# A change to a kernel

A Trainium2 kernel in raw Bass. Each change is traced through the code before it is run; then its result is given, and at the end why.

## The inputs

From the reference program:

~~~python
D_MODEL = 1024
BATCH = 1
SEQ = 256
DEPTH = 2
EPS = 1e-6
GLA_HEADS = 4
GLA_DK = 128
GLA_DV = 256
GLA_GATE_RANK = 16
GLA_GATE_TAU = 16.0
GLA_CHUNK = 64
GLA_PROJ = GLA_HEADS * (2 * GLA_DK + 2 * GLA_DV) + GLA_GATE_RANK
SWA_HEADS = 16
SWA_KV_HEADS = 4
SWA_GROUP = SWA_HEADS // SWA_KV_HEADS
SWA_HEAD_DIM = 64
SWA_WINDOW = 128
SWA_BLOCK = 128
ROT_DIM = SWA_HEAD_DIM // 4
ROPE_THETA = 500000.0
PEER_HEADS = 8
PEER_N_KEYS = 128
PEER_EXPERTS = PEER_N_KEYS * PEER_N_KEYS
PEER_TOPK = 16
PEER_QDIM = 256
PEER_BLOCK = 128
CHUNK = 64
Q_BLOCK = 128
D_FF = 4 * D_MODEL
A_HEADS = 4
A_DQK = 128
A_DV = D_MODEL // A_HEADS
B_HEADS = 8
B_NOPE = 128
B_ROPE = 64
B_VDIM = D_MODEL // B_HEADS
B_QLORA = 384
B_KVLORA = 256
ROPE_THETA_2 = 10000.0
N_A = DEPTH // 2
N_B = DEPTH - N_A
A_PROJ = A_HEADS * (2 * A_DQK + A_DV) + D_MODEL + 2 * A_HEADS
_drawn_inputs = setup_inputs
def setup_inputs(seed=0):
    out = dict(first_inputs(seed))
    for name, value in second_inputs(seed + 1).items():
        if name != "x":
            out[name + "_2"] = value
    return out
def setup_inputs(seed=0):
    import zlib
    import numpy as np
    out = dict(_drawn_inputs(seed))
    spreads = {}
    factors = {'norm_g': 3.314,
     'gla_b_g2': 4.359,
     'gla_norm_g': 7.062,
     'kv_mod_b': 6.407,
     'kv_norm_g': 8.0,
     'swa_sinks': 8.0,
     'mod_b_2': 2.682,
     'norm_g_2': 3.094,
     'a_head_norm_2': 8.0,
     'b_q_norm_2': 8.0,
     'kv_mod_b_2': 8.0,
     'kv_norm_2': 8.0,
     'kv_lora_norm_2': 8.0}
    for name, (base, spread) in spreads.items():
        noise = np.random.default_rng([zlib.crc32(name.encode()), seed]).standard_normal(out[name].shape)
        drawn = base * np.exp(spread * noise) if base else spread * noise
        out[name] = __import__('jax').numpy.asarray(drawn.astype(out[name].dtype))
    for name, factor in factors.items():
        out[name] = (out[name] * factor).astype(out[name].dtype)
    return out
~~~

## The kernel

This version passes the check below. Parts that the changes do not touch are left out, as marked.

~~~python
from contextlib import ExitStack
import numpy as np
import concourse.bass as bass
from concourse import mybir
from concourse.alu_op_type import AluOpType as ALU
ACT = mybir.ActivationFunctionType
AX = mybir.AxisListType.X
F32 = mybir.dt.float32
I32 = mybir.dt.int32
U32 = mybir.dt.uint32
F32R = mybir.dt.float32r
BF16 = mybir.dt.bfloat16
P = 128
D = 1024
DC = D // P
SEQ = 256
NT = SEQ // P
EPS = 1e-6
SLAB = 2048
# ... lines 20 to 22 left out
H_GLA, DV = 4, 256
GATE_TAU = 16.0
CHUNK = 64
SWA_H, SWA_KV, SWA_D = 16, 4, 64
# ... lines 27 to 29 left out
LORA_Q, LORA_KV, NOPE, ROPE, MLA_H = 384, 256, 128, 64, 8
FF = 4096
ROT1, ROT2 = 8, 32
PLAN = [("gla_qk", 4), ("gla_v", 4), ("gla_og", 4), ("gla_out", 4),
        ("peer_q0", 8), ("u0", 64), ("v0", 64),
        ("kv", 2), ("swa_q", 4), ("swa_out", 4),
        ("peer_q1", 8), ("u1", 64), ("v1", 64),
        ("ml_qk", 4), ("ml_v", 4), ("ml_o", 4), ("ml_out", 4), ("ffn1_0", 16), ("ffn2_0", 16),
        ("qa", 2), ("dkv", 2), ("qb_nope", 2), ("qb_rope", 1), ("ukv_k", 1), ("ukv_v", 1),
# ... lines 39 to 83 left out
for _name, _n in [("sinks", 16), ("gates_b", 8), ("inv", ROT1 + ROT2), ("gla_norm", DV), ("head_norm", D)]:
# ... lines 85 to 89 left out
TWO_PI_B = float(np.float32(round((TWO_PI - TWO_PI_A) * 2**21) / 2**21))
TWO_PI_C = float(np.float32(TWO_PI - TWO_PI_A - TWO_PI_B))
def build(nc, io, marks):
    new_marks = {}
    with ExitStack() as ctx:
# ... lines 95 to 118 left out
        after = sb("after", [P, 2 * P])
# ... lines 120 to 123 left out
        ps = ctx.enter_context(nc.psum_tensor("ps", [P, 8, BANK], F32))
# ... lines 125 to 138 left out
        class Area:
            def __init__(self, buf, at=0):
                self.buf, self.at = buf, at
            def take(self, *shape):
                n = int(np.prod(shape))
# ... lines 144 to 156 left out
        row = common.take(D)
# ... lines 158 to 190 left out
            def step(self, mark=None):
                self.n += 1
                if mark:
                    new_marks[mark] = (self.key, self.n)
                return 1
            def wait_ge(self, semaphore, value):
                if self.seen.get(id(semaphore), 0) < value:
                    self.seen[id(semaphore)] = value
                    self.eng.wait_ge(semaphore, value)
        def when(mark):
            key, value = marks.get(mark, ("V", 1))
            return sems[key], value
        def slab_done(s, mark=None):
# ... lines 204 to 211 left out
        gla_ng = G0.take(DV)
# ... lines 213 to 217 left out
        def load_inputs_sync(sp):
# ... lines 219 to 226 left out
            sp.dma_start(gla_ng, io["rows"][0, ROWS["gla_norm"]:ROWS["gla_norm"] + DV].partition_broadcast(P)).then_inc(inputs_landed, 16)
# ... lines 228 to 253 left out
        def first_mod_store(v, strips, bank):
            v.wait_ge(*when(f"first_strip{strips[1]}.sum"))
            for n, s in enumerate(strips):
# ... lines 257 to 259 left out
        def strip_sum_tensor(acc, bank, at=0):
# ... lines 261 to 264 left out
        def first_mod_tensor(t, strips, bank):
            for mark in free[bank]:
                t.wait_ge(*when(mark))
            for n, s in enumerate(strips):
# ... lines 269 to 330 left out
        def side_sums_tensor(t, stage, bank):
            for mark in free[bank]:
                t.wait_ge(*when(mark))
            for m, s in enumerate(SIDE_STRIPS[stage]):
# ... lines 335 to 337 left out
        def side_stores_vector(v, stage, bank):
            v.wait_ge(*when(f"side_sum{SIDE_STRIPS[stage][-1]}"))
            for m, s in enumerate(SIDE_STRIPS[stage]):
# ... lines 341 to 368 left out
        free = {b: [] for b in range(8)}
        def junk(n, size):
            return xn.rearrange("p a b -> p (a b)")[:, n * size:(n + 1) * size]
        def stats_scalar(a, name, after, src=None, n=D, parts=NT):
# ... lines 373 to 409 left out
        def turn_tensor(t, name, src, ready, bank=0, chunks=DC):
# ... lines 411 to 440 left out
        def gemm_T(t, name, weights, blocks, chunks, src, ready, bank=0, nbanks=4):
            per = min(blocks, 4 if chunks == 3 else SLAB // (chunks * P))
            for b in range(blocks):
                s = START[weights] + b // per
                w = slab(t, s) if b % per == 0 else ring[:, s % RING, :]
                bk = bank + (b // 2) % nbanks
                if b % 2 == 0:
                    for mark in free[bk]:
                        t.wait_ge(*when(mark))
                for c in range(chunks):
                    for mark in ready(c):
                        t.wait_ge(*when(mark))
                    at = (b % per) * chunks * P + c * P
                    ins = nc.tensor.matmul(ps[:, bk, (b % 2) * SEQ:(b % 2 + 1) * SEQ], w[:, at:at + P], src[:, c, :],
                                           start=(c == 0), stop=(c == chunks - 1))
                if b % per == per - 1:
# ... lines 457 to 459 left out
                if b % 2:
                    free[bk] = [f"{name}.out{b // 2}"]
        def gemm_M(t, name, weights, chunks, per, width, src, ready, bank=0):
# ... lines 463 to 467 left out
            for c in range(chunks):
                s = START[weights] + c // per
                w = slab(t, s) if c % per == 0 else ring[:, s % RING, :]
                for mark in ready(c):
                    t.wait_ge(*when(mark))
                for nb in range(nbs):
                    n = min(BANK, width - nb * BANK)
                    at = (c % per) * width + nb * BANK
# ... lines 476 to 484 left out
                elif c % per == per - 1:
                    ins.then_inc(slab_used, slab_done(s))
        def residual_vector(v, name, ready, bank=0, scale=None, returned=0):
# ... lines 488 to 503 left out
        def constants_gpsimd(g):
# ... lines 505 to 519 left out
            nc.gpsimd.memset(blockm[0:CHUNK, P + CHUNK:], NEG).then_inc(gpsimd_steps, g.step())
# ... lines 521 to 523 left out
            nc.gpsimd.memset(gmask_f[0:CHUNK, CHUNK:P], 0.0).then_inc(gpsimd_steps, g.step("constants"))
# ... lines 525 to 569 left out
        q = S1.take(H_GLA, SEQ)
        k = S1.take(H_GLA, SEQ)
        b_ = S1.take(H_GLA, SEQ)
        e_pos = S1.take(H_GLA, SEQ)
        e_neg = S1.take(H_GLA, SEQ)
        e_dec = S1.take(H_GLA, SEQ)
        kd = S1.take(NT, H_GLA, P)
        q_own = S1.take(H_GLA, NT, 2, P)
        sc_T = S1.take(NT, H_GLA, P)
        state = S1.take(3, H_GLA, DV)
# ... lines 580 to 583 left out
        v_, og = (small[:, n * NT * D:(n + 1) * NT * D].rearrange("p (a b) -> p a b", a=NT) for n in range(2))
        b_flat = b_.rearrange("p a b -> p (a b)")
        NCH = SEQ // CHUNK
        def gla_tensor(t):
            gemm_T(t, "gla_qk", "gla_qk", 8, DC, hT, lambda c: [f"n1.T{c}"])
            for mark in free[4]:
                t.wait_ge(*when(mark))
            for c in range(DC):
                ins = nc.tensor.matmul(ps[0:16, 4, 0:SEQ], gla_wgl[:, c, :], hT[:, c, :], start=(c == 0), stop=(c == DC - 1))
            ins.then_inc(tensor_steps, t.step("gl.full"))
            gemm_z(t)
            gemm_M(t, "gla_v", "gla_v", DC, 2, D, hT, lambda c: [], bank=0)
            first_mod_tensor(t, (2, 3), 7)
            for i in range(NT):
                for mark in free[4 + i]:
                    t.wait_ge(*when(mark))
                t.wait_ge(*when("gla.kd_T"))
                for h in range(H_GLA):
                    ins = nc.tensor.transpose(ps[:, 4 + i, h * P:(h + 1) * P], kdT[:, h, i * P:(i + 1) * P], ident[:, :])
                ins.then_inc(tensor_steps, t.step(f"gla.kd_turned{i}"))
                free[4 + i] = [f"gla.kd{i}"]
            for i in range(NT):
                for mark in free[6 + i]:
                    t.wait_ge(*when(mark))
                t.wait_ge(*when("gla.kt"))
                for h in range(H_GLA):
                    ins = nc.tensor.matmul(ps[:, 6 + i, h * P:(h + 1) * P], kt[:, h, i * P:(i + 1) * P],
                                           q[:, h, i * P:(i + 1) * P], start=True, stop=True)
                ins.then_inc(tensor_steps, t.step(f"gla.scores{i}"))
# ... lines 613 to 634 stand in the diff
                for g in range(2):
                    bk = (0 if i == 0 else 2) + g
                    for mark in free[bk]:
                        t.wait_ge(*when(mark))
                    for h in (2 * g, 2 * g + 1):
                        o = ps[:, bk, (h % 2) * DV:(h % 2 + 1) * DV]
                        srcs = [n for n in (2 * i, 2 * i + 1) if n > 0]
                        nc.tensor.matmul(o, sc_T[:, i, h, :], v_[:, i, h * DV:(h + 1) * DV], start=True, stop=False)
                        for n in srcs:
                            t.wait_ge(*when(f"gla.state{n - 1}"))
                            ins = nc.tensor.matmul(o, q_own[:, h, i, n % 2, :], state[:, n - 1, h, :],
                                                   start=False, stop=(n == srcs[-1]))
                    ins.then_inc(tensor_steps, t.step(f"gla.o{i}{g}"))
                    free[bk] = [f"gla.oc{i}{g}"]
            turn_tensor(t, "gla.on", lambda i, c: o_[:, i, c * P:(c + 1) * P], lambda i, c: [f"gla.gated{i}"], bank=4)
            row_from_col(t, "g1_0", None, 0, "T")
            gemm_M(t, "gla_out", "gla_out", DC, 2, D, yT, lambda c: [f"gla.on.T{c}"], bank=0)
        kdT, kt = e_dec, k
        def gemm_z(t):
            t.wait_ge(*when("glT"))
            for h in range(H_GLA):
                for mark in free[5 + h // 2]:
                    t.wait_ge(*when(mark))
                ins = nc.tensor.matmul(ps[:, 5 + h // 2, (h % 2) * SEQ:(h % 2 + 1) * SEQ],
                                       gla_wg2[0:16, h * P:(h + 1) * P], glT[0:16, :], start=True, stop=True)
                if h % 2:
                    ins.then_inc(tensor_steps, t.step(f"z.full{h // 2}"))
            free[5], free[6] = ["gla.z"], ["gla.z"]
            free[4] = ["glT"]
        def gla_scalar(a):
# ... lines 665 to 677 left out
            for g in range(4):
                a.wait_ge(*when(f"gla_v.full{g}"))
                nc.scalar.activation(v_[:, g % 2, (g // 2) * BANK:(g // 2 + 1) * BANK], ps[:, g, :], ACT.Copy) \
                    .then_inc(scalar_steps, a.step(f"gla_v.out{g}"))
# ... lines 682 to 688 left out
            for i in range(NT):
                a.wait_ge(*when(f"gla.kd_turned{i}"))
                nc.scalar.activation(kd[:, i, :, :].rearrange("p a b -> p (a b)"), ps[:, 4 + i, :], ACT.Copy) \
                    .then_inc(scalar_steps, a.step(f"gla.kd{i}"))
# ... lines 693 to 696 left out
            for i in range(NT):
                for g in range(2):
                    bk = 2 * i + g
                    a.wait_ge(*when(f"gla.o{i}{g}"))
                    for h in (2 * g, 2 * g + 1):
                        nc.scalar.activation(junk(4 * i + h, DV), ps[:, bk, (h % 2) * DV:(h % 2 + 1) * DV], ACT.Square,
                                             accum_out=stat[:, 4 * i + h:4 * i + h + 1]) \
                            .then_inc(scalar_steps, a.step("gla.r.ss"))
                    nc.scalar.activation(o_[:, i, g * BANK:(g + 1) * BANK], ps[:, bk, :], ACT.Copy) \
                        .then_inc(scalar_steps, a.step(f"gla.oc{i}{g}"))
            std_scalar(a, "gla.r", 8)
        def gla_vector(v):
            for h in range(H_GLA):
# ... lines 710 to 724 left out
            nc.vector.memset(restart.rearrange("p (n c) -> p n c", c=CHUNK)[:, :, 0:1], 0.0) \
# ... lines 726 to 730 left out
            b4 = b_flat.rearrange("p (n c) -> p n c", c=CHUNK)
            nc.vector.tensor_tensor(restart.rearrange("p (n c) -> p n c", c=CHUNK),
                                    b4[:, :, CHUNK - 1:CHUNK].to_broadcast([P, H_GLA * NCH, CHUNK]), b4,
# ... lines 734 to 741 left out
            nc.vector.tensor_tensor(kf, kf, en, ALU.mult).then_inc(vector_steps, v.step("gla.kt"))
# ... lines 743 to 745 left out
            for n in range(2):
                for i in range(NT):
                    nc.vector.tensor_copy(q_own[:, :, i, n, n * CHUNK:(n + 1) * CHUNK],
                                          q[:, :, i * P + n * CHUNK:i * P + (n + 1) * CHUNK]) \
                        .then_inc(vector_steps, v.step("gla.q_own"))
            first_mod_store(v, (2, 3), 7)
            for i in range(NT):
# ... lines 753 to 756 left out
                nc.vector.copy_predicated(st, gmask_f.bitcast(U32).unsqueeze(1).to_broadcast([P, H_GLA, P]),
                                          ps[:, 6 + i, :].rearrange("p (a b) -> p a b", a=H_GLA)) \
# ... lines 759 to 761 left out
            for n in range(NCH - 1):
                bk = 4 + 2 * (n % 2)
                v.wait_ge(*when(f"gla.kv{n}"))
                for h in range(H_GLA):
                    src = ps[:, bk + h // 2, (h % 2) * DV:(h % 2 + 1) * DV]
                    if n == 0:
                        ins = nc.vector.tensor_copy(state[:, 0, h, :], src)
                    else:
                        at = (n + 1) * CHUNK - 1
                        ins = nc.vector.scalar_tensor_tensor(out=state[:, n, h, :], in0=state[:, n - 1, h, :],
                                                             scalar=e_pos[:, h, at:at + 1], in1=src,
                                                             op0=ALU.mult, op1=ALU.add)
                    ins.then_inc(vector_steps, v.step(f"gla.state{n}"))
                v.wait_ge(vector_steps, v.n)
            v.wait_ge(*when("gla_og.out3"))
            nc.vector.tensor_tensor(og.rearrange("p a (h e) -> p (a h) e", e=DV),
                                    og.rearrange("p a (h e) -> p (a h) e", e=DV),
                                    gla_ng.unsqueeze(1).to_broadcast([P, NT * H_GLA, DV]), ALU.mult) \
                .then_inc(vector_steps, v.step())
            rstd_vector(v, "gla.r", DV, 8)
            for i in range(NT):
                v.wait_ge(*when(f"gla.oc{i}0"))
                v.wait_ge(*when(f"gla.oc{i}1"))
                for h in range(H_GLA):
                    cut = slice(h * DV, (h + 1) * DV)
# ... lines 787 to 815 left out
        def take_bf16(*shape):
            n = int(np.prod(shape))
# ... lines 818 to 826 left out
        def split_gemm_T(t, name, weights, blocks, hi, lo, nbanks=4):
            for b in range(blocks):
                tile = TILE0[weights] + b
                bk = (b // 2) % nbanks
                out = ps[:, bk, (b % 2) * SEQ:(b % 2 + 1) * SEQ]
                if b % 2 == 0:
                    for mark in free[bk]:
                        t.wait_ge(*when(mark))
                t.eng.wait_ge(hi_made, tile + 1)
                for part, src in (("hi", hi), ("lo", lo)):
# ... lines 837 to 847 left out
                if b % 2:
                    new_marks[f"{name}.full{b // 2}"] = ("L", 2 + tile + 1)
                    free[bk] = [f"{name}.out{b // 2}"]
        def peer_score_tensor(t, l):
            split_gemm_T(t, f"pq{l}", f"peer_q{l}", 2 * PEER_H, hT_hi, hT_lo)
            for i in range(NT):
                for g in range(2 * PEER_H):
                    bk = 4 + (4 * i + g // 4) % 4
                    if g % 4 == 0:
                        for mark in free[bk]:
                            t.wait_ge(*when(mark))
                        t.wait_ge(*when(f"pq{l}.out{min(7, 2 * (g // 4) + 1)}"))
                    ins = nc.tensor.matmul(ps[:, bk, (g % 4) * KEYS:(g % 4 + 1) * KEYS], peer_qT[:, g, i * P:(i + 1) * P],
                                           subk[:, l, g % 2, :], start=True, stop=True)
                    if g % 4 == 3:
                        ins.then_inc(tensor_steps, t.step(f"sc{l}.full{i}{g // 4}"))
                        free[bk] = [f"sc{l}.out{i}{g // 4}"]
# ... lines 865 to 903 left out
        def split_hi_scalar(a, name, i, j, e, per=4):
# ... lines 905 to 907 left out
            if name in ("v0", "v1"):
                a.eng.wait_ge(lo_free, i * (2 * per) + (tile + 1))
                nc.scalar.activation(gate_hi[:, e, :], at(gate, i, 2 * per * SEQ, (2 * j + e) * SEQ, SEQ), ACT.Copy)
            a.eng.wait_ge(slab_landed[slot][e], i * (8 * per) + 16 * (s // RING + 1))
            a.eng.wait_ge(hi_free, i * (2 * per) + (tile + 1))
# ... lines 913 to 960 left out
            def step(i, first=False):
                for j in range(8):
                    for e in range(2):
                        split_hi_scalar(a, f"u{l}", i, j, e, 8)
                    if j:
                        drain(i, j - 1)
                    elif not first:
                        drain(i - 1, 7)
                    if j == 4 and isinstance(i, int) and i == 3:
                        a.wait_ge(*when(f"chosen{l}"))
                        w = e_sel[:, 2, :, :].rearrange("p a b -> p (a b)")
                        nc.scalar.activation(w, w, ACT.Exp).then_inc(scalar_steps, a.step(f"weights{l}.exp"))
# ... lines 973 to 990 left out
        def peer_choose_vector(v, l):
            for c in range(DC):
                v.wait_ge(*when(f"pq{l}.hi{c}"))
                nc.vector.tensor_tensor(hT_lo[:, c, :], hT[:, c, :], hT_hi[:, c, :].bitcast(F32), ALU.subtract) \
                    .then_inc(vector_steps, v.step(f"pq{l}.lo{c}"))
            for i in range(NT):
# ... lines 997 to 1012 left out
                for part, (op, n) in enumerate(((ALU.logical_shift_right, 4), (ALU.bitwise_and, 15))):
# ... lines 1014 to 1017 left out
                    for hh in range(2):
                        cut = slice(hh * 64, hh * 64 + 64)
# ... lines 1020 to 1025 left out
                        ids = top_if.rearrange("p (h q) k -> p h q k", q=2)[:, 4 * hh:4 * hh + 4, part, :]
# ... lines 1027 to 1079 left out
        def routes_group_vector(v, p, i, j, first):
# ... lines 1081 to 1083 left out
            def pairs(ap):
# ... lines 1085 to 1094 left out
            equal = pairs(hot_r[r][0])
            nc.vector.tensor_tensor(equal, of_key((p % 2) * HALF, HALF), of_token(0, HALF),
                                    ALU.is_equal).then_inc(hot_equal, 1)
            nc.vector.tensor_tensor(pairs(hot_c[r]), of_key(0, KEYS), of_token(1, KEYS),
                                    ALU.is_equal).then_inc(hot_cols, 1)
            v.eng.wait_ge(hot_equal, i * 8 + (p * GROUPS + j + 1))
            for m in reversed(range(W_PARTS)):
                ins = nc.vector.tensor_tensor(pairs(hot_r[r][m]), equal, of_token(2 + m, HALF), ALU.mult)
# ... lines 1103 to 1167 left out
        def peer_out_tensor(t, l):
            t.eng.wait_ge(u_drained, (l + 1) * 68)
            for b in range(4):
                for n in range(4):
                    nc.tensor.matmul(ps[:, b, n * P:(n + 1) * P], zeros[:, :], zeros[:, :], start=(n == 0), stop=True,
                                     skip_group_check=True)
            first_tile = TILE0[f"v{l}"]
            before = LOOP_STRIPS * DC * l
            def body(i, routes, strip):
                for j in range(8):
# ... lines 1178 to 1181 left out
                    for e in range(2):
                        tile = first_tile + 2 * j + e
                        t.eng.wait_ge(hi_made, i * 16 + (tile + 1))
                        for w, g in ((split_hi, gate_hi), (split_hi, gate_lo), (split_lo, gate_hi)):
# ... lines 1186 to 1189 left out
                            for n in range(NT):
                                for nb in range(2):
                                    ins = nc.tensor.matmul(ps[:, 2 * nb + n, :], g[:, e, n * P:(n + 1) * P],
                                                           w[:, e, nb * BANK:(nb + 1) * BANK],
                                                           start=False, stop=True, skip_group_check=True)
# ... lines 1195 to 1221 left out
        def double_norm_vector(v, name, gain, sc, sh, gain2, sc2, sh2, dst2):
# ... lines 1223 to 1230 left out
            turned_vector(v, name, dst2, lambda c: scale_c2[:, c:c + 1], lambda c: modc[:, PLACE[sh2], c:c + 1], out=f"{name}.kv")
            turned_vector(v, name, hT, lambda c: scale_c[:, c:c + 1], lambda c: modc[:, PLACE[sh], c:c + 1])
        def rope_vector(v, buf, i, half, off, tmp):
            heads = buf.shape[1]
            x1, x2 = buf[:, :, 0:half], buf[:, :, half:2 * half]
            s, c = (trig[:, n, i, off:off + half].unsqueeze(1).to_broadcast([P, heads, half]) for n in range(2))
            t4 = [tmp[:, n * heads * half:(n + 1) * heads * half].rearrange("p (h d) -> p h d", h=heads)
# ... lines 1238 to 1241 left out
            v.wait_ge(vector_steps, v.n)
            nc.vector.tensor_tensor(x1, t4[0], t4[1], ALU.subtract).then_inc(vector_steps, v.step())
            nc.vector.tensor_tensor(x2, t4[2], t4[3], ALU.add).then_inc(vector_steps, v.step())
        def copy_scalar(a, name, dsts, bank, func=ACT.Copy, width=BANK):
            for n, dst in enumerate(dsts):
                a.wait_ge(*when(f"{name}.full{n}"))
                nc.scalar.activation(dst, ps[:, bank(n), 0:width], func) \
                    .then_inc(scalar_steps, a.step(f"{name}.out{n}"))
        def token_tiles(buf, width=D):
            return [buf[:, n % 2, (n // 2) * BANK:min(width, (n // 2 + 1) * BANK)]
                    for n in range(2 * ((width + BANK - 1) // BANK))]
        class Attention:
            def __init__(self, name, heads, area):
                self.name, self.heads, self.dv = name, heads, D // heads
                self.per = [4, 2]
                self.groups = [heads // p for p in self.per]
                self.prob = [area.take(heads, P), area.take(heads, 2 * P)]
                self.probT = [area.take(heads, P), area.take(heads, 2 * P)]
                self.st = area.take(2, 6, 16)
                self.bank, n = {}, 0
                for i in range(NT):
                    for g in range(self.groups[i]):
                        self.bank["s", i, g] = n % 8
                        n += 1
                for i in range(NT):
                    for g in range(self.groups[i]):
                        self.bank["t", i, g] = n % 8
                        n += 1
# ... lines 1270 to 1275 stand in the diff
            for i in range(NT):
                for g in range(at_.groups[i]):
# ... lines 1278 to 1289 stand in the diff
            nm = at_.name
            for i in range(NT):
                for g in range(at_.groups[i]):
                    bk = at_.bank["t", i, g]
                    for mark in free[bk]:
                        t.wait_ge(*when(mark))
                    t.wait_ge(*when(f"{nm}.p{i}.{g}"))
                    flat = at_.prob[i].rearrange("p h k -> p (h k)")
                    for n in range(4):
                        ins = nc.tensor.transpose(ps[:, bk, n * P:(n + 1) * P],
                                                  flat[:, (4 * g + n) * P:(4 * g + n + 1) * P], ident[:, :])
                    ins.then_inc(tensor_steps, t.step(f"{nm}.t{i}.{g}"))
                    free[bk] = [f"{nm}.tc{i}.{g}"]
                hb = at_.heads // 2
                for b in range(2):
                    bk = at_.bank["o", i, b]
                    for mark in free[bk]:
                        t.wait_ge(*when(mark))
                    for h in range(b * hb, (b + 1) * hb):
                        t.wait_ge(*when(f"{nm}.tc{i}.{h // at_.per[i]}"))
                        for kt in range(i + 1):
                            ins = nc.tensor.matmul(ps[:, bk, (h - b * hb) * at_.dv:(h - b * hb + 1) * at_.dv],
                                                   at_.probT[i][:, h, kt * P:(kt + 1) * P], values(kt, h),
                                                   start=(kt == 0), stop=(kt == i))
                    ins.then_inc(tensor_steps, t.step(f"{nm}.o{i}.{b}"))
                    free[bk] = [f"{nm}.oc{i}.{b}"]
        MX, NM, DEN, RD, EX = range(5)
        def softmax_vector(v, at_, dst, scale, mask, sinks=None):
            nm, H = at_.name, at_.heads
            for i in range(NT):
                for g in range(at_.groups[i]):
                    v.wait_ge(*when(f"{nm}.s{i}.{g}"))
                    hs = slice(at_.per[i] * g, at_.per[i] * (g + 1))
                    n = (i + 1) * P
                    nc.vector.scalar_tensor_tensor(
                        out=at_.prob[i][:, hs, :],
                        in0=ps[:, at_.bank["s", i, g], :].rearrange("p (h k) -> p h k", k=n), scalar=scale,
                        in1=mask(i).unsqueeze(1).to_broadcast([P, at_.per[i], n]), op0=ALU.mult, op1=ALU.add) \
# ... lines 1328 to 1353 left out
        def softmax_scalar(a, at_, sinks=False):
            nm, H = at_.name, at_.heads
            for i in range(NT):
                st = at_.st[:, i]
                a.wait_ge(*when(f"{nm}.nm{i}"))
                for h in range(H):
                    nc.scalar.activation(at_.prob[i][:, h, :], at_.prob[i][:, h, :], ACT.Exp,
                                         bias=st[:, NM, h:h + 1], accum_out=st[:, DEN, h:h + 1]) \
                        .then_inc(scalar_steps, a.step(f"{nm}.p{i}.{h // at_.per[i]}"))
# ... lines 1363 to 1372 left out
        def attended_vector(v, at_, dst, i):
            nm, hb = at_.name, at_.heads // 2
# ... lines 1375 to 1395 left out
        def swa_tensor(t):
            norm_tensor(t, "n1_1")
            gemm_M(t, "kv", "kv", DC, 4, BANK, kvT, lambda c: [f"n1_1.kv.T{c}"], bank=4)
# ... lines 1399 to 1402 left out
            def products(h, i, kt):
                lo = SWA_D * (h // 4 % 2)
                own = kt if i else 0
                return [(qT_s[lo:lo + SWA_D, 4 * (h // 8) + h % 4, i * P:(i + 1) * P],
                         kT_s[lo:lo + SWA_D, h // 8, own * P:(own + 1) * P])]
            scores_tensor(t, swa, products, ["swa_k.T1", "swa_qt.T7"])
            values_tensor(t, swa, lambda kt, h: kv_s[:, kt, 256 + SWA_D * (h // 4):256 + SWA_D * (h // 4 + 1)])
# ... lines 1410 to 1413 left out
        def swa_scalar(a):
            norm_scalar(a, "n1_1", ["peer0.res.x"])
            copy_scalar(a, "kv", token_tiles(kv_s, BANK), lambda n: 4 + n)
            copy_scalar(a, "swa_q", token_tiles(q_s), lambda n: n)
            softmax_scalar(a, swa, sinks=True)
        def swa_vector(v):
            double_norm_vector(v, "n1_1", col("norm1", 2), MOD1[1] + SC1, MOD1[1] + SH1,
                               col("kvn1"), KVMOD1 + 1, KVMOD1, kvT)
            for i in range(NT):
                v.wait_ge(*when(f"kv.out{i}"))
# ... lines 1424 to 1457 left out
        def post_scalar(a, name, bank=0):
# ... lines 1459 to 1465 left out
        def post_vector(v, name, gain, g, row_bank, bank=0):
# ... lines 1467 to 1480 left out
        ml_q = L.take(H_GLA, SEQ)
        ml_k = L.take(H_GLA, SEQ)
# ... lines 1483 to 1486 left out
        ml_diag = L.take(NT, H_GLA, P)
        ml_g = L.take(NT, 8)
        ml_lf = L.take(NT, H_GLA)
        ml_F = L.take(NT, H_GLA)
        ml_r = L.take(NT, H_GLA)
        ml_t = L.take(NT, H_GLA)
        mls = Attention("ml", H_GLA, L)
        assert L.at <= KEYS * SEQ
        def mlstm_tensor(t):
# ... lines 1496 to 1526 left out
            scores_tensor(t, mls, lambda h, i, kt: [(ml_q[:, h, i * P:(i + 1) * P], ml_k[:, h, kt * P:(kt + 1) * P])],
                          ["ml_qk.out3"])
            t.wait_ge(*when("ml_v.out3"))
            values_tensor(t, mls, lambda kt, h: ml_v[:, kt, h * DV:(h + 1) * DV])
# ... lines 1531 to 1534 left out
        def mlstm_scalar(a):
# ... lines 1536 to 1549 left out
            for i in range(NT):
                for h in range(H_GLA):
# ... lines 1552 to 1556 left out
            for i in range(NT):
                a.wait_ge(*when(f"ml.oc{i}.1"))
                for h in range(H_GLA):
                    nc.scalar.activation(junk(4 * i + h, DV), ml_h[:, i, h * DV:(h + 1) * DV], ACT.Square,
# ... lines 1561 to 1564 left out
        def mlstm_vector(v):
# ... lines 1566 to 1583 left out
            nc.vector.tensor_tensor(ml_diag.rearrange("p a b c -> p (a b) c"),
                                    ident[:, :].unsqueeze(1).to_broadcast([P, NT * H_GLA, P]),
                                    ml_r.rearrange("p a b -> p (a b)").unsqueeze(2)
                                    .to_broadcast([P, NT * H_GLA, P]), ALU.mult) \
                .then_inc(vector_steps, v.step("ml.diag"))
            for i in range(NT):
                for kt in range(i + 1):
                    v.wait_ge(*when(f"ml.rows{kt}"))
                    mask = after[:, P:2 * P] if kt == i else after[:, 0:P]
                    nc.vector.tensor_tensor(mls.prob[i][:, :, kt * P:(kt + 1) * P],
                                            ps[:, 6 + kt, :].rearrange("p (a b) -> p a b", a=H_GLA),
                                            mask.unsqueeze(1).to_broadcast([P, H_GLA, P]), ALU.add) \
# ... lines 1596 to 1607 left out
            for i in range(NT):
                st = mls.st[:, i]
                v.wait_ge(*when(f"ml.e{i}"))
                for g in range(mls.groups[i]):
                    v.wait_ge(*when(f"ml.s{i}.{g}"))
                    hs = slice(mls.per[i] * g, mls.per[i] * (g + 1))
# ... lines 1614 to 1640 left out
            rstd_vector(v, "ml.r2", DV, 8)
            for i in range(NT):
                for h in range(H_GLA):
                    cut = slice(h * DV, (h + 1) * DV)
# ... lines 1645 to 1656 left out
        def mlp_tensor(t, l):
# ... lines 1658 to 1661 left out
            for c in range(DC):
                t.wait_ge(*when(f"m2_{l}.hi{c}"))
                t.wait_ge(*when(f"m2_{l}.lo{c}"))
# ... lines 1665 to 1689 left out
            def step(i, first):
                for j in range(4):
                    t.eng.wait_ge(hid_made, i * 4 + (l * 16 + j + 1))
                    for e in range(2):
                        tile = TILE0[f"ffn2_{l}"] + 2 * j + e
                        c0 = 2 * j + e
                        t.eng.wait_ge(hi_made, i * 8 + (tile + 1))
                        for w, h in ((split_hi, hid_hi), (split_hi, hid_lo), (split_lo, hid_hi)):
                            if w is split_lo:
                                t.eng.wait_ge(lo_made, i * 8 + (tile + 1))
                            for nb in range(2):
                                for n in range(NT):
                                    src = h[:, 8 * i + c0, n * P:(n + 1) * P]
                                    ins = nc.tensor.matmul(ps[:, 4 + 2 * nb + n, :], src,
                                                           w[:, e, nb * BANK:(nb + 1) * BANK],
                                                           start=(first and c0 == 0 and h is hid_hi and w is split_hi),
                                                           stop=True, skip_group_check=True)
                                    if w is split_lo and nb == 0 and n == 0:
                                        ins.then_inc(hi_free, 1)
                        ins.then_inc(lo_free, 1)
# ... lines 1710 to 1726 left out
            def step(i):
                for j in range(4):
                    for e in range(2):
                        split_hi_scalar(a, f"ffn1_{l}", i, j, e)
                    if j:
                        drain(i, j - 1)
                    else:
                        drain(i - 1, 3)
# ... lines 1735 to 1756 left out
        def mlp_vector(v, l):
# ... lines 1758 to 1760 left out
            for c in range(DC):
                v.wait_ge(*when(f"m2_{l}.hi{c}"))
                nc.vector.tensor_tensor(mlp_lo[:, c, :], hT[:, c, :], mlp_hi[:, c, :].bitcast(F32), ALU.subtract) \
                    .then_inc(vector_steps, v.step(f"m2_{l}.lo{c}"))
# ... lines 1765 to 1767 left out
            with v.eng.Fori(0, MLP_STEPS) as i:
                for j in range(4):
                    h = hid[:, j, :]
                    hi, lo = (part[:, bass.ds(i * 8 + 2 * j, 2), :].rearrange("p a b -> p (a b)")
# ... lines 1772 to 1777 left out
                    nc.vector.tensor_tensor(lo, h, hi.bitcast(F32), ALU.subtract).then_inc(hid_made, 1)
            v.seen.clear()
            post_rest_vector(v, f"f2_{l}", 0, bank=4)
        M_ = Area(gate, LAYER)
        kvT2 = M_.take(DC, SEQ)
        qa = M_.take(NT, LORA_Q)
        ckv = M_.take(NT, LORA_KV + ROPE)
        qaT = M_.take(3, SEQ)
        ckvT = M_.take(2, SEQ)
        qnT = M_.take(MLA_H, SEQ)
        knT = M_.take(MLA_H, SEQ)
        q_r = M_.take(NT, MLA_H * ROPE)
        k_r = M_.take(NT, 2 * ROPE)
        qrT = M_.take(4, SEQ)
        krT = M_.take(1, SEQ)
        v_m = M_.take(NT, D)
        tmp_m = M_.take(4 * MLA_H * ROT2)
        o_m = kvT2.rearrange("p a b -> p (a b)").rearrange("p (a b) -> p a b", a=NT)
        mla = Attention("mla", MLA_H, M_)
        assert M_.at <= KEYS * SEQ
        def mla_tensor(t):
            norm_tensor(t, "m1_1")
            gemm_M(t, "qa", "qa", DC, 4, LORA_Q, hT, lambda c: [f"m1_1.T{c}"], bank=4)
            gemm_M(t, "dkv", "dkv", DC, 4, LORA_KV + ROPE, kvT2, lambda c: [], bank=6)
            turn_tensor(t, "qat", lambda i, c: qa[:, i, c * P:(c + 1) * P], lambda i, c: ["mla.qa"], bank=0, chunks=3)
            turn_tensor(t, "ckvt", lambda i, c: ckv[:, i, c * P:(c + 1) * P], lambda i, c: ["mla.qa"], bank=2, chunks=2)
            gemm_T(t, "qn", "qb_nope", MLA_H, 3, qaT, lambda c: [f"qat.T{c}"], bank=4)
            gemm_M(t, "qr", "qb_rope", 3, 3, BANK, qaT, lambda c: [], bank=0)
            gemm_T(t, "kn", "ukv_k", MLA_H, 2, ckvT, lambda c: [f"ckvt.T{c}"], bank=4)
            gemm_M(t, "vm", "ukv_v", 2, 2, D, ckvT, lambda c: [], bank=0)
# ... lines 1808 to 1816 stand in the diff
            turned_out_tensor(t, "mla_turn", o_m, lambda i, c: f"mla.oc{i}.{c // 4}")
            post_tensor(t, "mla_out", 4)
            gemm_M(t, "mla_out", "mla_out", DC, 2, D, yT, lambda c: [f"mla_turn.T{c}"], bank=0)
            side_sums_tensor(t, "mla", 7)
        def mla_scalar(a):
            norm_scalar(a, "m1_1", ["f2_0.x"])
            copy_scalar(a, "qa", [qa[:, i, :] for i in range(NT)], lambda n: 4 + n, width=LORA_Q)
            copy_scalar(a, "dkv", [ckv[:, i, :] for i in range(NT)], lambda n: 6 + n, width=LORA_KV + ROPE)
            a.wait_ge(scalar_steps, a.n)
            for i in range(NT):
                nc.scalar.activation(junk(2 * i, BANK)[:, 0:LORA_Q], qa[:, i, :], ACT.Square,
                                     accum_out=stat[:, i:i + 1]).then_inc(scalar_steps, a.step("mla.ss"))
                nc.scalar.activation(junk(2 * i + 1, BANK)[:, 0:LORA_KV], ckv[:, i, 0:LORA_KV], ACT.Square,
                                     accum_out=stat[:, 2 + i:3 + i]).then_inc(scalar_steps, a.step("mla.ss"))
            std_scalar(a, "mla", 4)
            pair = [slice(2 * g, 2 * g + 2) for g in range(4)]
            copy_scalar(a, "qn", [qnT[:, c, :].rearrange("p a b -> p (a b)") for c in pair], lambda n: 4 + n)
            copy_scalar(a, "qr", [q_r[:, i, :] for i in range(NT)], lambda n: n)
            copy_scalar(a, "kn", [knT[:, c, :].rearrange("p a b -> p (a b)") for c in pair], lambda n: 4 + n)
            copy_scalar(a, "vm", token_tiles(v_m), lambda n: n)
            softmax_scalar(a, mla)
            post_scalar(a, "mla_out")
        def mla_vector(v):
            double_norm_vector(v, "m1_1", col("norm2", 4), MOD2[1] + SC1, MOD2[1] + SH1,
                               col("kvn2"), KVMOD2 + 1, KVMOD2, kvT2)
            side_chunks_vector(v, "mla", 0, 10)
            v.wait_ge(*when("mla.ss"))
            for cut, n in (((0, 2), LORA_Q), ((2, 4), LORA_KV)):
                nc.vector.tensor_scalar(stat[:, 16 + cut[0]:16 + cut[1]], stat[:, cut[0]:cut[1]], 1.0 / n, EPS,
# ... lines 1846 to 1859 left out
            for i in range(NT):
                nc.vector.tensor_copy(k_r[:, i, :].rearrange("p (a b) -> p a b", a=2),
                                      ckv[:, i, LORA_KV:].unsqueeze(1).to_broadcast([P, 2, ROPE])) \
                    .then_inc(vector_steps, v.step())
            side_chunks_vector(v, "mla", 10, 14)
            for i in range(NT):
                v.wait_ge(*when(f"qr.out{i}"))
                rope_vector(v, q_r[:, i, :].rearrange("p (h d) -> p h d", d=ROPE), i, ROT2, ROT1, tmp_m)
            v.wait_ge(vector_steps, v.n)
            nc.vector.tensor_copy(stat[:, 63:64], stat[:, 63:64]).then_inc(vector_steps, v.step("mla.rot"))
            turned_vector(v, "krt", krT, bank=4, chunks=1)
            turned_vector(v, "qrt", qrT, bank=5, chunks=4)
            softmax_vector(v, mla, o_m, float(NOPE + ROPE) ** -0.5,
# ... lines 1873 to 1910 left out
        def _(sp):
# ... lines 1912 to 1914 left out
            for name, n in PLAN:
                tiles = TILE0.get(name)
                if spans and tiles is None and spans[-1][2] is None:
                    spans[-1] = (spans[-1][0], START[name] + n, None)
                else:
                    spans.append((START[name], START[name] + n, tiles))
            def used_up(a, tiles, n, e):
                if tiles is None:
                    return slab_used, n + (PLAIN[a])
                return lo_made, n * 2 + (tiles + e + 1)
            halves = [slice(e * D, (e + 1) * D) for e in range(2)]
            for k, (a, end, tiles) in enumerate(spans):
# ... lines 1927 to 1933 left out
                with sp.Fori(1, (end - a) // RING) as i:
                    for j in range(RING):
                        for e in range(2):
                            sp.wait_ge(*used_up(a, tiles, i * RING + (j - RING), e))
# ... lines 1938 to 1940 left out
                for s in range(a + (end - a) // RING * RING, end):
                    for e in range(2):
                        sp.wait_ge(*used_up(a, tiles, s - RING - a, e))
# ... lines 1944 to 2017 left out
    return new_marks
def pack(inputs):
    f = np.float32
    def T(w):
        k, n = w.shape
        b = w.reshape(k // P, P, n // P, P).transpose(2, 1, 0, 3).reshape(n // P, P, -1)
        per = 4 if k == LORA_Q else SLAB // b.shape[2]
        b = b.reshape(n // P // per, per, P, -1).transpose(0, 2, 1, 3).reshape(n // P // per, P, -1)
        return fill(b)
    def M(w, per):
        k, n = w.shape
        return fill(w.reshape(k // P // per, per, P, n).transpose(0, 2, 1, 3).reshape(k // P // per, P, -1))
    def fill(b):
        out = np.zeros((b.shape[0], P, SLAB), f)
        out[:, :, :b.shape[2]] = b
        return out
    def vec(a, n):
        return np.asarray(a).reshape(-1, n, P).transpose(2, 0, 1).reshape(P, -1)
    g = {k: np.asarray(v) for k, v in inputs.items()}
    gin, ain = g["gla_w_in"][0], g["a_w_in_2"][0]
    qb = g["b_w_qb_2"][0].reshape(LORA_Q, MLA_H, NOPE + ROPE)
    ukv = g["w_ukv_2"].reshape(LORA_KV, MLA_H, 2 * P)
    order = [8 * (c // 4) + c % 4 + 4 * j for c in range(8) for j in range(2)]
    swa_q = g["swa_w_q"][0].reshape(D, SWA_H, SWA_D)[:, order].reshape(D, D)
    parts = {
        "gla_qk": T(gin[:, :D]), "gla_v": M(gin[:, D:2 * D], 2), "gla_og": M(gin[:, 2 * D:3 * D], 2),
        "gla_out": M(g["gla_w_out"][0], 2), "kv": M(g["kv_w"], 4), "swa_q": M(swa_q, 2),
        "swa_out": M(g["swa_w_out"][0], 2),
# ... lines 2046 to 2052 stand in the diff
    }
    for l in range(2):
        parts[f"peer_q{l}"] = T(g["peer_w_q"][l])
        u = g["peer_u"][l].reshape(64, 2, P, DC, P).transpose(0, 4, 1, 3, 2).reshape(64, P, SLAB)
        parts[f"u{l}"] = u
        parts[f"v{l}"] = g["peer_v"][l].reshape(64, 2, P, D).transpose(0, 2, 1, 3).reshape(64, P, SLAB)
        parts[f"ffn1_{l}"] = T(g["ffn_w1_2"][l])
        parts[f"ffn2_{l}"] = M(g["ffn_w2_2"][l], 2)
    stream = np.empty((N_SLABS, P, SLAB), f)
    for name, n in PLAN:
        assert parts[name].shape[0] == n, name
        stream[START[name]:START[name] + n] = parts[name]
    def strips(w):
        return w.reshape(DC, P, -1, D).transpose(2, 0, 1, 3).reshape(-1, P, D)
    mod = np.concatenate([strips(g["mod_w"][0]), strips(g["mod_w"][1]), strips(g["kv_mod_w"]),
                          strips(g["mod_w_2"][0]), strips(g["mod_w_2"][1]), strips(g["kv_mod_w_2"])])
    mod = mod.reshape(STRIPS, DC, P, D)[ORDER].reshape(-1, P, D)
    mod_b = np.concatenate([vec(g[n], 8) for n in ("mod_b", "kv_mod_b", "mod_b_2", "kv_mod_b_2")], axis=1)
    mod_b = mod_b.reshape(P, STRIPS, 8)[:, ORDER].reshape(P, -1)
    colv = np.concatenate([
        vec(g["c"], 8), vec(g["c_2"], 8), mod_b, vec(g["norm_g"], 8), vec(g["kv_norm_g"], 8), vec(g["final_norm_g"], 8),
        vec(g["norm_g_2"], 8), vec(g["kv_norm_2"], 8), vec(g["gla_b_g2"], 4), vec(g["b_q_norm_2"], 3),
        vec(g["kv_lora_norm_2"], 2)], axis=1)
    inv1 = f(500000.0) ** (-np.arange(0, 2 * ROT1, 2, dtype=f) / f(2 * ROT1))
    inv2 = f(10000.0) ** (-np.arange(0, 2 * ROT2, 2, dtype=f) / f(2 * ROT2))
    rowv = np.concatenate([g["swa_sinks"].ravel(), g["a_b_gates_2"].ravel(), inv1, inv2, g["gla_norm_g"].ravel(),
                           g["a_head_norm_2"].ravel()])[None].astype(f)
    pos = np.concatenate([g["positions"].reshape(NT, P).T, g["positions_2"].reshape(NT, P).T], axis=1)
    def chunked(w):
        return w.reshape(DC, P, -1).transpose(1, 0, 2)
    c = np.ascontiguousarray
    return {
        "stream": stream, "mod": c(mod), "cols": c(colv), "rows": rowv, "pos": c(pos).astype(np.int32),
        "subk": c(g["peer_subkeys"].transpose(3, 0, 1, 2)), "w_gates": c(chunked(ain[:, 3 * D:])),
        "w_gl": c(chunked(gin[:, 3 * D:])), "w_g2": c(g["gla_w_g2"][0]),
        "x": c(g["x"].reshape(NT, P, D).transpose(1, 0, 2)),
    }
def kernel(**inputs):
# ... lines 2091 to 2103 left out
    return np.ascontiguousarray(np.asarray(out).transpose(1, 0, 2)).reshape(1, SEQ, D)
~~~

## The check

Each version is built for the chip and then run in the instruction-level simulator with its race detector on. The run must end, and the outputs must be finite and agree with the reference within bounds. A version can fail by a data race, a semaphore race, a deadlock, NaN or inf, wrong values, a read of memory that it has not written, or a refusal by the build. The simulator fills memory that was never written with NaN and refuses most reads of bytes that still belong to an earlier tile.

## Change 1, to the kernel above

~~~diff
--- before.py
+++ after.py
@@ -613,22 +613,27 @@
                 free[6 + i] = [f"gla.masked{i}"]
             gemm_M(t, "gla_og", "gla_og", DC, 2, D, hT, lambda c: [], bank=0)
             first_mod_tensor(t, (4, 5), 7)
-            for n in range(NCH - 1):
-                i, lo = n // 2, (n % 2) * CHUNK
-                bk = 4 + 2 * (n % 2)
-                for mark in free[bk]:
-                    t.wait_ge(*when(mark))
-                for mark in free[bk + 1]:
-                    t.wait_ge(*when(mark))
-                t.wait_ge(*when(f"gla.kd{i}"))
-                t.wait_ge(*when(f"gla_v.out{i}"))
-                t.wait_ge(*when(f"gla_v.out{2 + i}"))
+            for group in ((0, 1), (2,)):
+                for n in group:
+                    bk = 4 + 2 * (n % 2)
+                    for mark in free[bk]:
+                        t.wait_ge(*when(mark))
+                    for mark in free[bk + 1]:
+                        t.wait_ge(*when(mark))
+                    i = n // 2
+                    t.wait_ge(*when(f"gla.kd{i}"))
+                    t.wait_ge(*when(f"gla_v.out{i}"))
+                    t.wait_ge(*when(f"gla_v.out{2 + i}"))
                 for h in range(H_GLA):
-                    ins = nc.tensor.matmul(ps[:, bk + h // 2, (h % 2) * DV:(h % 2 + 1) * DV],
-                                           kd[lo:lo + CHUNK, i, h, :], v_[lo:lo + CHUNK, i, h * DV:(h + 1) * DV],
-                                           start=True, stop=True)
-                ins.then_inc(tensor_steps, t.step(f"gla.kv{n}"))
-                free[bk] = free[bk + 1] = [f"gla.state{n}"]
+                    for n in group:
+                        i, lo = n // 2, (n % 2) * CHUNK
+                        bk = 4 + 2 * (n % 2)
+                        ins = nc.tensor.matmul(ps[:, bk + h // 2, (h % 2) * DV:(h % 2 + 1) * DV],
+                                               kd[lo:lo + CHUNK, i, h, :], v_[lo:lo + CHUNK, i, h * DV:(h + 1) * DV],
+                                               start=True, stop=True)
+                        if h == H_GLA - 1:
+                            ins.then_inc(tensor_steps, t.step(f"gla.kv{n}"))
+                            free[bk] = free[bk + 1] = [f"gla.state{n}"]
             for i in range(NT):
                 t.wait_ge(*when(f"gla.masked{i}"))
                 t.wait_ge(*when("gla.q_own"))
@@ -1270,6 +1275,8 @@
                     for b in range(2):
                         self.bank["o", i, b] = n % 8
                         n += 1
+        def half_rows_order(heads, tiles):
+            return [hh * tiles + kt for kt in range(tiles) for hh in range(heads)]
         def scores_tensor(t, at_, products, ready):
             for mark in ready:
                 t.wait_ge(*when(mark))
@@ -1278,12 +1285,12 @@
                     bk = at_.bank["s", i, g]
                     for mark in free[bk]:
                         t.wait_ge(*when(mark))
-                    for hh in range(at_.per[i]):
-                        for kt in range(i + 1):
-                            pairs = products(at_.per[i] * g + hh, i, kt)
-                            to = ps[:, bk, (hh * (i + 1) + kt) * P:(hh * (i + 1) + kt + 1) * P]
-                            for n, (a, b) in enumerate(pairs):
-                                ins = nc.tensor.matmul(to, a, b, start=(n == 0), stop=(n == len(pairs) - 1))
+                    pairs = [products(at_.per[i] * g + hh, i, kt) for hh in range(at_.per[i]) for kt in range(i + 1)]
+                    kinds = len(pairs[0])
+                    for n in range(kinds):
+                        for m in (range(len(pairs)) if n == 0 else half_rows_order(at_.per[i], i + 1)):
+                            ins = nc.tensor.matmul(ps[:, bk, m * P:(m + 1) * P], *pairs[m][n], start=(n == 0),
+                                                   stop=(n == kinds - 1), skip_group_check=kinds > 1)
                     ins.then_inc(tensor_steps, t.step(f"{at_.name}.s{i}.{g}"))
                     free[bk] = [f"{at_.name}.sc{i}.{g}"]
         def values_tensor(t, at_, values):
@@ -1808,9 +1815,9 @@
             turn_tensor(t, "krt", lambda i, c: k_r[:, i, :], lambda i, c: ["mla.rot"], bank=4, chunks=1)
             turn_tensor(t, "qrt", lambda i, c: q_r[:, i, c * P:(c + 1) * P], lambda i, c: ["mla.rot"], bank=5, chunks=4)
             def products(h, i, kt):
-                lo = ROPE * (h // 4)
+                lo = ROPE * (h % 2)
                 return [(qnT[:, h, i * P:(i + 1) * P], knT[:, h, kt * P:(kt + 1) * P]),
-                        (qrT[lo:lo + ROPE, h % 4, i * P:(i + 1) * P], krT[lo:lo + ROPE, 0, kt * P:(kt + 1) * P])]
+                        (qrT[lo:lo + ROPE, h // 2, i * P:(i + 1) * P], krT[lo:lo + ROPE, 0, kt * P:(kt + 1) * P])]
             scores_tensor(t, mla, products, ["krt.T0", "qrt.T3", "qn.out3", "kn.out3"])
             t.wait_ge(*when("vm.out3"))
             values_tensor(t, mla, lambda kt, h: v_m[:, kt, h * P:(h + 1) * P])
@@ -2046,7 +2053,7 @@
         "ml_qk": T(ain[:, :D]), "ml_v": M(ain[:, D:2 * D], 2), "ml_o": M(ain[:, 2 * D:3 * D], 2),
         "ml_out": M(g["a_w_out_2"][0], 2), "qa": M(g["b_w_qa_2"][0], 4), "dkv": M(g["w_dkv_2"], 4),
         "qb_nope": T(np.ascontiguousarray(qb[:, :, :NOPE]).reshape(LORA_Q, -1)),
-        "qb_rope": M(np.ascontiguousarray(qb[:, [0, 4, 1, 5, 2, 6, 3, 7], NOPE:]).reshape(LORA_Q, -1), 3),
+        "qb_rope": M(np.ascontiguousarray(qb[:, :, NOPE:]).reshape(LORA_Q, -1), 3),
         "ukv_k": T(np.ascontiguousarray(ukv[:, :, :P]).reshape(LORA_KV, -1)),
         "ukv_v": M(np.ascontiguousarray(ukv[:, :, P:]).reshape(LORA_KV, -1), 2),
         "mla_out": M(g["b_w_o_2"][0], 2),
~~~

### Trace

1. The diff in order.
   - Hunk 1, `gla_tensor`: the loop `for n in range(NCH - 1)` becomes groups (0, 1) and (2,). Waits are hoisted per group, and matmuls are interleaved by `h` then `n`. It touches banks 4 to 7, `kd`, `v_`, the marks `gla.kv{n}` and `free[4..7]`.
   - Hunk 2: a new helper `half_rows_order`.
   - Hunk 3, `scores_tensor`: per bank, all first products of the group are now issued, then all second products in the helper's order, with `skip_group_check=kinds > 1`. It serves `swa`, `mls` and `mla`.
   - Hunk 4, `mla_tensor.products`: `lo` goes from `h // 4` to `h % 2`, and the `qrT` chunk from `h % 4` to `h // 2`.
   - Hunk 5, `pack`: the head permutation of `qb_rope` is dropped.

2. Hunk 1, first group. For n=0, bk=4, rows 0:64; for n=1, bk=6, rows 64:128; both have i=0. Waits: `free[4]`, `free[5]`, `free[6]`, `free[7]`, `gla.kd0`, `gla_v.out0`, `gla_v.out2`. Issue order: h=0 to banks 4 and 6, h=1 to 4 and 6, h=2 to 5 and 7, h=3 to 5 and 7. At h=3, n=0 increments and names `gla.kv0`; the next matmul names `gla.kv1`. Each write has start and stop together, so clearing bits in a bank loses nothing. The Trainium skill's tensor-engine page says matmuls start and end in program order, so `gla.kv0` on the last n=0 matmul covers the earlier three.
   Do neighbouring matmuls of different row halves share a bank? Banks 4 and 6 differ, as do 5 and 7, so they do not.

3. Could the hoisted waits on banks 6 and 7 deadlock, now that they precede `gla.kv0`? `free[6]` comes from the masked scores, which the vector queue handles before its state loop. `free[7]` comes from `first_mod_tensor(t, (4, 5), 7)`, whose release line is left out. The old order already needed that release before kv1, and the printed vector state loop runs n=0,1,2 with nothing between that could release it. A release placed after that loop on the vector queue would have hung the passing version, so none waits on state0 there. Group (2,) waits on `free[4] = free[5] = ["gla.state0"]`, which vector posts after kv0. That question closes on the state loop's `v.wait_ge(*when(f"gla.kv{n}"))`.

4. Last trip, n=2: i=1, lo=0, bk=4, with `gla.kd1`, `gla_v.out1` and `gla_v.out3` waited on. Four matmuls, then `gla.kv2`; `free[4]` and `free[5]` become state2, while 6 and 7 keep state1. These are the former values.

5. Hunks 4 and 5 together. `qr` produces `q_r` with 8 heads of 64 in natural order. `turn_tensor` for "qrt" transposes columns `c * P:(c + 1) * P`, so chunk c holds head 2c on partitions 0:64 and head 2c+1 on 64:128. Head 5: chunk 2, lo=64, which matches `h // 2` and `ROPE * (h % 2)`. The old permutation put heads c and c+4 in chunk c, consistent with the removed indexing. `k_r` holds the key twice (`to_broadcast([P, 2, ROPE])`), so `krT` has the same key in either half. `rope_vector` rotates each head alike. The relabelling is sound.

6. Hunk 3, columns. The list comprehension indexes m = hh*(i+1)+kt, equal to the old column `(hh * (i + 1) + kt)`. For i=0 (per=4, tiles=1) the helper gives [0,1,2,3]; for i=1 (per=2, tiles=2) it gives [0,2,1,3]. Each index appears once. For `swa` and `mls`, `kinds` is 1: start and stop are both true in the former order, so nothing changes there.

7. Hunk 3 with `mla`, kinds=2. Take i=0, g=0, bk=0, outputs of 128 partitions.
   - n=0: m=0 start=True, stop=False on columns 0:128; then m=1 start=True on 128:256; m=2; m=3.
   - n=1: m=0..3 with start=False.
   What state do the bits have when n=1 begins? The PSUM page of the Trainium skill states that a starting matmul clears the written bits of the whole 2 KiB bank over the quadrants it writes, while data stays. All four outputs share bank 0 and all four quadrants. After m=3's start only columns 384:512 have bits set; those of 0:384 are clear.
   The n=1 matmul on m=0 therefore finds its bits clear and overwrites the nope product with the rope product. So do m=1 and m=2; only m=3 accumulates. In the old code, each column finished both products before the next column's start, so no open sum was hit.

8. A middle trip: i=1, g=2, heads 4 and 5, order [0,2,1,3]. Starts run m=0,1,2,3, so only m=3 (head 5, kt=1) keeps its bits. m=0, 2 and 1 are overwritten by rope alone. The last trip, g=3, behaves likewise. Three of every four score blocks lack the 128-wide nope product.
   Does anything restore it? `softmax_vector` reads the bank directly through `scalar_tensor_tensor` after `mla.s{i}.{g}`, with scale and mask only. Does `skip_group_check` alter the flags? It is also passed in `peer_out_tensor`, where `start=(n == 0)` gives one start per bank before start=False matmuls; there is no sign that it changes accumulation.

9. Another point in the same lines: the n=1 matmuls alternate K=64 row tiles (lo=0, then 64) into one bank with nothing between. The PSUM page warns that two row tiles must not write one bank at the same time and that hardware can report a collision. Formerly, all heads in a group had one `lo`, and a full-row matmul stood between. Whether the race detector models this overlap inside one engine's queue cannot be settled from the printed lines. It is a possible conflict, not a certain one.

10. Size of the damage: the scores lose the larger part of their contraction (128 of 192), with `b_q_norm_2` and `kv_lora_norm_2` scaled by 8, so the softmax weights shift strongly. Values remain finite: the softmax still normalises what it gets, and all bytes read are written.

11. Weighing: hunks 1, 4 and 5 hold up. The `start=(n == 0)` on every m of a shared bank destroys three quarters of the MLA partial sums on every schedule, without an error. The row-tile overlap in one bank is the rival, and would be met earlier if it is reported. The forecast is finite but wrong values.

Verdict before the run: it gives wrong values (chance of passing: 5 in 100).

### Result

The version failed with a data race.

~~~text
PsumBankConflict: PSUM bank conflict (core 0): PE WRITE(ps) and the earlier PE WRITE(ps) both use PSUM bank 0, partitions 0-31, and nothing orders them: the earlier instruction is PE instruction #15482 and engine PE is only synchronized with PE instructions through #15477. PSUM collision: two Tensor Engine matmuls from different row tiles (stationary operands at SBUF partitions 0 and 64, tiling mode 64x128) write the same PSUM bank quadrant (partitions 0-127 and 0-127) without ordering. The PE array runs different row tiles of one tiling mode concurrently; on trn2 this is NRT error 1004 (PSUM_COLLISION) at 4 or more fp32 columns per matmul and silently wrong sums at 1-2 columns.
Prior Instruction I-21729 :  PE Matmult out=[dt.float32@ps_set:[[4096, 128], [1, 128]]] in=[dt.float32@gate_set+17280:[[32768, 64], [1, 128]], dt.float32@gate_set+16256:[[32768, 64], [1, 128]]] start_tensor_calc=False stop_tensor_calc=True tile_size=(64, 128) tile_position=(0, 0) 
Current Instruction I-21730 :  PE Matmult out=[dt.float32@ps_set+128:[[4096, 128], [1, 128]]] in=[dt.float32@gate_set+2114432:[[32768, 64], [1, 128]], dt.float32@gate_set+2113408:[[32768, 64], [1, 128]]] start_tensor_calc=False stop_tensor_calc=True tile_size=(64, 128) tile_position=(64, 0) 
~~~

## Trying a fix

Step 9 found it: I-21729 and I-21730 are the rope products of heads 0 and 1, tile positions (0, 0) and (64, 0), both in bank 0. The `h % 2` layout set it off. Each bank needs one half, with halves paired across banks; step 7's starts need mending too.

~~~diff
--- before.py
+++ after.py
@@ -1276,22 +1276,28 @@
                         self.bank["o", i, b] = n % 8
                         n += 1
-        def half_rows_order(heads, tiles):
-            return [hh * tiles + kt for kt in range(tiles) for hh in range(heads)]
         def scores_tensor(t, at_, products, ready):
             for mark in ready:
                 t.wait_ge(*when(mark))
             for i in range(NT):
-                for g in range(at_.groups[i]):
-                    bk = at_.bank["s", i, g]
-                    for mark in free[bk]:
-                        t.wait_ge(*when(mark))
-                    pairs = [products(at_.per[i] * g + hh, i, kt) for hh in range(at_.per[i]) for kt in range(i + 1)]
-                    kinds = len(pairs[0])
+                kinds = len(products(0, i, 0))
+                half = at_.groups[i] // 2
+                sets = [(g, g + half) for g in range(half)] if kinds > 1 else [(g,) for g in range(at_.groups[i])]
+                for group in sets:
+                    for g in group:
+                        for mark in free[at_.bank["s", i, g]]:
+                            t.wait_ge(*when(mark))
+                    pairs = {g: [products(at_.per[i] * g + hh, i, kt) for hh in range(at_.per[i]) for kt in range(i + 1)]
+                             for g in group}
+                    count = at_.per[i] * (i + 1)
                     for n in range(kinds):
-                        for m in (range(len(pairs)) if n == 0 else half_rows_order(at_.per[i], i + 1)):
-                            ins = nc.tensor.matmul(ps[:, bk, m * P:(m + 1) * P], *pairs[m][n], start=(n == 0),
-                                                   stop=(n == kinds - 1), skip_group_check=kinds > 1)
-                    ins.then_inc(tensor_steps, t.step(f"{at_.name}.s{i}.{g}"))
-                    free[bk] = [f"{at_.name}.sc{i}.{g}"]
+                        for m in range(count):
+                            for g in group:
+                                bk = at_.bank["s", i, g]
+                                ins = nc.tensor.matmul(ps[:, bk, m * P:(m + 1) * P], *pairs[g][m][n],
+                                                       start=(n == 0 and (m == 0 or kinds == 1)),
+                                                       stop=(n == kinds - 1), skip_group_check=kinds > 1)
+                                if n == kinds - 1 and m == count - 1:
+                                    ins.then_inc(tensor_steps, t.step(f"{at_.name}.s{i}.{g}"))
+                                    free[bk] = [f"{at_.name}.sc{i}.{g}"]
         def values_tensor(t, at_, values):
             nm = at_.name
@@ -1816,7 +1822,7 @@
             turn_tensor(t, "qrt", lambda i, c: q_r[:, i, c * P:(c + 1) * P], lambda i, c: ["mla.rot"], bank=5, chunks=4)
             def products(h, i, kt):
-                lo = ROPE * (h % 2)
+                lo = ROPE * (h // 4)
                 return [(qnT[:, h, i * P:(i + 1) * P], knT[:, h, kt * P:(kt + 1) * P]),
-                        (qrT[lo:lo + ROPE, h // 2, i * P:(i + 1) * P], krT[lo:lo + ROPE, 0, kt * P:(kt + 1) * P])]
+                        (qrT[lo:lo + ROPE, h % 4, i * P:(i + 1) * P], krT[lo:lo + ROPE, 0, kt * P:(kt + 1) * P])]
             scores_tensor(t, mla, products, ["krt.T0", "qrt.T3", "qn.out3", "kn.out3"])
             t.wait_ge(*when("vm.out3"))
@@ -2054,5 +2060,5 @@
         "ml_out": M(g["a_w_out_2"][0], 2), "qa": M(g["b_w_qa_2"][0], 4), "dkv": M(g["w_dkv_2"], 4),
         "qb_nope": T(np.ascontiguousarray(qb[:, :, :NOPE]).reshape(LORA_Q, -1)),
-        "qb_rope": M(np.ascontiguousarray(qb[:, :, NOPE:]).reshape(LORA_Q, -1), 3),
+        "qb_rope": M(np.ascontiguousarray(qb[:, [0, 4, 1, 5, 2, 6, 3, 7], NOPE:]).reshape(LORA_Q, -1), 3),
         "ukv_k": T(np.ascontiguousarray(ukv[:, :, :P]).reshape(LORA_KV, -1)),
         "ukv_v": M(np.ascontiguousarray(ukv[:, :, P:]).reshape(LORA_KV, -1), 2),
~~~

Groups g and g + half hold heads below 4 and from 4 up, so alternating rope products use rows 0 and 64 in different banks. One start per bank clears the bits before any sum opens; later first products overwrite, then rope adds. The six MLA score banks are distinct, so hoisted waits close no cycle. Marks s1.2 and s1.1 swap order, which a counting wait allows. The remaining risk is the open sums under the simulator's accumulation model. Chance of passing: 88 in 100.

The patched version passed the check.

The run confirms that the race is gone and the values agree with the reference; it was not on a chip. The patch cures the fault and mends the starts. It gives up the parity layout, hunks 4 and 5, and the helper's order. Alternating rope halves stay, now across two banks. "Each bank needs one half" is too strong: a semaphore wait between the halves would also order them (not run). Hunk 1 passed only with the rest.

## Why change 1 failed

The Trainium skill's PSUM page rules that matmuls of different row tiles must not write one bank quadrant at the same time. Completion in program order does not help, because such matmuls overlap. Before the change, `ROPE * (h // 4)` gave each MLA score bank a single row half. A chip would be harmed: the page measures error 1004 at 4 or more fp32 columns, and these matmuls have 128.

The trace in hindsight. Step 9 reached the real cause, then set it aside: "cannot be settled from the printed lines". The facts it held were enough to expect a report. The PSUM page measures the collision, each matmul writes `m * P:(m + 1) * P`, 128 columns, and the check runs a race detector. In the i=0 order [0, 1, 2, 3] the halves run 0, 64, 0, 64 in bank 0, on every run.

Step 11 ranked the lost partial sums first, though wrong values appear only when outputs are compared, after the matmuls have run. Its claim that "hunks 1, 4 and 5 hold up" fails for hunk 4, whose alternating `lo` meets the back-to-back rope products of hunk 3. Step 5 tested only that the data match, not at which row half neighbouring matmuls start. Step 2 asked the row-half question of hunk 1, where the banks differ.

The second fault, in steps 7 and 8, follows from the PSUM page's clearing rule, but its effect was not shown by a run. The patched version lacks it: `start=(n == 0 and (m == 0 or kinds == 1))` clears a two-product bank once, at its first matmul.

To carry over. When a change reorders half-row matmuls or alters which partitions their operands start at, list the start partition and PSUM bank of each of them: two row tiles of one tiling mode that write one bank quadrant with nothing ordering them can collide, even on one engine's queue.
